# Spreading the MLA head transposes and attention-output transposes through the attention phases, and moving some PSUM evacuations to ScalarE

A Trainium2 kernel in raw Bass, reviewed for correctness before it was run.

## The reference

~~~python
import math
import jax, jax.numpy as jnp
from jax import lax
import numpy as np
D_MODEL = 1024
BATCH = 1
SEQ = 512
DEPTH = 1
MEM_LEN = 256
ROPE_THETA = 10000.0
RMS_EPS = 1e-6
Q_BLOCK = 128
MLA_HEADS = 8
MLA_NOPE = 64
MLA_ROPE = 32
MLA_V = 64
MLA_Q_RANK = 256
MLA_KV_RANK = 128
SWA_HEADS = 8
SWA_KV_HEADS = 2
SWA_HEAD_DIM = 64
SWA_WINDOW = 128
XA_HEADS = 4
XA_HEAD_DIM = 128
N_EXPERTS = 32
TOP_K = 4
D_EXPERT = 1024
SWIGLU_ALPHA = 1.702
SWIGLU_LIMIT = 7.0
MOE_BLOCK = 128
N_BRANCHES = 3
COL_MLA_Q = MLA_Q_RANK
COL_MLA_KV = MLA_KV_RANK
COL_MLA_KR = MLA_ROPE
COL_SWA_Q = SWA_HEADS * SWA_HEAD_DIM
COL_SWA_K = SWA_KV_HEADS * SWA_HEAD_DIM
COL_SWA_V = SWA_KV_HEADS * SWA_HEAD_DIM
COL_XA_Q = XA_HEADS * XA_HEAD_DIM
COL_GATES = N_BRANCHES * D_MODEL
IN_SPLITS = (
    COL_MLA_Q,
    COL_MLA_Q + COL_MLA_KV,
    COL_MLA_Q + COL_MLA_KV + COL_MLA_KR,
    COL_MLA_Q + COL_MLA_KV + COL_MLA_KR + COL_SWA_Q,
    COL_MLA_Q + COL_MLA_KV + COL_MLA_KR + COL_SWA_Q + COL_SWA_K,
    COL_MLA_Q + COL_MLA_KV + COL_MLA_KR + COL_SWA_Q + COL_SWA_K + COL_SWA_V,
    COL_MLA_Q + COL_MLA_KV + COL_MLA_KR + COL_SWA_Q + COL_SWA_K + COL_SWA_V + COL_XA_Q,
)
D_IN_PROJ = COL_MLA_Q + COL_MLA_KV + COL_MLA_KR + COL_SWA_Q + COL_SWA_K + COL_SWA_V + COL_XA_Q + COL_GATES
kernel_name = "hybrid_mla_swa_xattn_moe_layer"
def rms_norm(x, g):
    xf = x.astype(jnp.float32)
    y = xf * lax.rsqrt(jnp.mean(xf * xf, axis=-1, keepdims=True) + RMS_EPS)
    return (y * g.astype(jnp.float32)).astype(x.dtype)
def rope(x, positions):
    d = x.shape[-1]
    inv_freq = ROPE_THETA ** (-jnp.arange(0, d, 2, dtype=jnp.float32) / d)
    ang = positions.astype(jnp.float32)[..., None] * inv_freq
    cos = jnp.cos(ang)[:, :, None, :]
    sin = jnp.sin(ang)[:, :, None, :]
    xf = x.astype(jnp.float32)
    x1, x2 = xf[..., : d // 2], xf[..., d // 2:]
    out = jnp.concatenate([x1 * cos - x2 * sin, x2 * cos + x1 * sin], axis=-1)
    return out.astype(x.dtype)
def mla_attention(q, k, v):
    b, s, h, dq = q.shape
    dv = v.shape[-1]
    nb = s // Q_BLOCK
    scale = 1.0 / math.sqrt(dq)
    qb = q.reshape(b, nb, Q_BLOCK, h, dq).transpose(1, 0, 2, 3, 4)
    kpos = jnp.arange(s)
    def block(args):
        q_blk, start = args
        sc = jnp.einsum('bqhd,bkhd->bhqk', q_blk, k).astype(jnp.float32) * scale
        qpos = start + jnp.arange(Q_BLOCK)
        sc = jnp.where(kpos[None, :] <= qpos[:, None], sc, -jnp.inf)
        p = jax.nn.softmax(sc, axis=-1).astype(v.dtype)
        return jnp.einsum('bhqk,bkhd->bqhd', p, v)
    o = lax.map(block, (qb, jnp.arange(nb) * Q_BLOCK))
    return o.transpose(1, 0, 2, 3, 4).reshape(b, s, h * dv)
def swa_attention(q, k, v, sinks):
    b, s, hq, dh = q.shape
    hkv = k.shape[2]
    grp = hq // hkv
    w = SWA_WINDOW
    nb = s // w
    scale = 1.0 / math.sqrt(dh)
    qb = q.reshape(b, nb, w, hkv, grp, dh)
    kb = k.reshape(b, nb, w, hkv, dh)
    vb = v.reshape(b, nb, w, hkv, dh)
    zpad = jnp.zeros_like(kb[:, :1])
    kk = jnp.concatenate([jnp.concatenate([zpad, kb[:, :-1]], axis=1), kb], axis=2)
    vv = jnp.concatenate([jnp.concatenate([zpad, vb[:, :-1]], axis=1), vb], axis=2)
    sc = jnp.einsum('bnqhgd,bnkhd->bnhgqk', qb, kk).astype(jnp.float32) * scale
    qi = jnp.arange(w)[:, None]
    kj = jnp.arange(2 * w)[None, :]
    diff = qi + w - kj
    band = (diff >= 0) & (diff < w)
    blk_ok = (jnp.arange(nb)[:, None, None] > 0) | (kj >= w)[None]
    mask = band[None] & blk_ok
    sc = jnp.where(mask[None, :, None, None], sc, -jnp.inf)
    sink = jnp.broadcast_to(sinks.astype(jnp.float32).reshape(1, 1, hkv, grp, 1, 1),
                            sc.shape[:-1] + (1,))
    p = jax.nn.softmax(jnp.concatenate([sc, sink], axis=-1), axis=-1)[..., :-1]
    o = jnp.einsum('bnhgqk,bnkhd->bnqhgd', p.astype(v.dtype), vv)
    return o.reshape(b, s, hq * dh)
def cross_attention(q, km, vm):
    scale = 1.0 / math.sqrt(q.shape[-1])
    sc = jnp.einsum('bshd,bmhd->bhsm', q, km).astype(jnp.float32) * scale
    p = jax.nn.softmax(sc, axis=-1).astype(vm.dtype)
    o = jnp.einsum('bhsm,bmhd->bshd', p, vm)
    return o.reshape(q.shape[0], q.shape[1], -1)
def moe_ffn(xt, w_router, b_router, w_gate_up, b_gate_up, w_down, b_down):
    t, d = xt.shape
    tk = t * TOP_K
    logits = (xt @ w_router + b_router).astype(jnp.float32)
    top_vals, top_idx = lax.top_k(logits, TOP_K)
    gates = jax.nn.softmax(top_vals, axis=-1).astype(xt.dtype)
    flat_e = top_idx.reshape(-1)
    order = jnp.argsort(flat_e)
    sorted_e = flat_e[order]
    counts = jax.ops.segment_sum(jnp.ones((tk,), jnp.int32), flat_e, num_segments=N_EXPERTS)
    padded = ((counts + MOE_BLOCK - 1) // MOE_BLOCK) * MOE_BLOCK
    padded_end = jnp.cumsum(padded)
    padded_start = padded_end - padded
    group_start = jnp.cumsum(counts) - counts
    rank = jnp.arange(tk) - group_start[sorted_e]
    dest = padded_start[sorted_e] + rank
    n_blocks = -(-tk // MOE_BLOCK) + N_EXPERTS
    n_rows = n_blocks * MOE_BLOCK
    token_of_row = jnp.full((n_rows,), t, jnp.int32).at[dest].set((order // TOP_K).astype(jnp.int32))
    weight_of_row = jnp.zeros((n_rows,), xt.dtype).at[dest].set(gates.reshape(-1)[order])
    block_expert = jnp.clip(jnp.searchsorted(padded_end, jnp.arange(n_blocks) * MOE_BLOCK, side='right'),
                            0, N_EXPERTS - 1)
    xpad = jnp.concatenate([xt, jnp.zeros((1, d), xt.dtype)], axis=0)
    def expert_block(args):
        rows, e = args
        xb = xpad[rows]
        gu = xb @ w_gate_up[e] + b_gate_up[e]
        x_glu = jnp.minimum(gu[:, :D_EXPERT], SWIGLU_LIMIT)
        x_lin = jnp.clip(gu[:, D_EXPERT:], -SWIGLU_LIMIT, SWIGLU_LIMIT)
        hdn = x_glu * jax.nn.sigmoid(SWIGLU_ALPHA * x_glu) * (x_lin + 1.0)
        return hdn @ w_down[e] + b_down[e]
    y = lax.map(expert_block, (token_of_row.reshape(n_blocks, MOE_BLOCK), block_expert))
    y = y.reshape(n_rows, d) * weight_of_row[:, None]
    out = jnp.zeros((t + 1, d), xt.dtype).at[token_of_row].add(y)
    return out[:t]
def setup_inputs(seed: int = 0) -> dict:
    key = jax.random.key(seed)
    ks = jax.random.split(key, 32)
    f32 = jnp.float32
    def w(k, shape, fan_in):
        return jax.random.normal(k, shape, f32) * (fan_in ** -0.5)
    def gain(k, shape):
        return 1.0 + 0.05 * jax.random.normal(k, shape, f32)
    def bias(k, shape):
        return 0.01 * jax.random.normal(k, shape, f32)
    L = DEPTH
    return {
        "x": jax.random.normal(ks[0], (BATCH, SEQ, D_MODEL), f32),
        "mem": jax.random.normal(ks[1], (BATCH, MEM_LEN, D_MODEL), f32),
        "positions": jnp.broadcast_to(jnp.arange(SEQ, dtype=jnp.int32), (BATCH, SEQ)),
        "g_mix": gain(ks[2], (L, D_MODEL)),
        "w_in": w(ks[3], (L, D_MODEL, D_IN_PROJ), D_MODEL),
        "g_mla_q": gain(ks[4], (L, MLA_Q_RANK)),
        "w_mla_uq": w(ks[5], (L, MLA_Q_RANK, MLA_HEADS * (MLA_NOPE + MLA_ROPE)), MLA_Q_RANK),
        "g_mla_kv": gain(ks[6], (L, MLA_KV_RANK)),
        "w_mla_ukv": w(ks[7], (L, MLA_KV_RANK, MLA_HEADS * (MLA_NOPE + MLA_V)), MLA_KV_RANK),
        "w_mla_o": w(ks[8], (L, MLA_HEADS * MLA_V, D_MODEL), MLA_HEADS * MLA_V),
        "swa_sinks": 0.5 * jax.random.normal(ks[9], (L, SWA_HEADS), f32),
        "w_swa_o": w(ks[10], (L, SWA_HEADS * SWA_HEAD_DIM, D_MODEL), SWA_HEADS * SWA_HEAD_DIM),
        "g_mem": gain(ks[11], (L, D_MODEL)),
        "w_mem_kv": w(ks[12], (L, D_MODEL, 2 * XA_HEADS * XA_HEAD_DIM), D_MODEL),
        "w_xa_o": w(ks[13], (L, XA_HEADS * XA_HEAD_DIM, D_MODEL), XA_HEADS * XA_HEAD_DIM),
        "b_gate": bias(ks[14], (L, COL_GATES)),
        "w_out": w(ks[15], (L, D_MODEL, D_MODEL), D_MODEL),
        "g_ffn": gain(ks[16], (L, D_MODEL)),
        "w_router": w(ks[17], (L, D_MODEL, N_EXPERTS), D_MODEL),
        "b_router": bias(ks[18], (L, N_EXPERTS)),
        "w_gate_up": w(ks[19], (L, N_EXPERTS, D_MODEL, 2 * D_EXPERT), D_MODEL),
        "b_gate_up": bias(ks[20], (L, N_EXPERTS, 2 * D_EXPERT)),
        "w_down": w(ks[21], (L, N_EXPERTS, D_EXPERT, D_MODEL), D_EXPERT),
        "b_down": bias(ks[22], (L, N_EXPERTS, D_MODEL)),
        "g_final": gain(ks[23], (D_MODEL,)),
    }
def reference(x, mem, positions, g_mix, w_in, g_mla_q, w_mla_uq, g_mla_kv, w_mla_ukv, w_mla_o,
              swa_sinks, w_swa_o, g_mem, w_mem_kv, w_xa_o, b_gate, w_out, g_ffn,
              w_router, b_router, w_gate_up, b_gate_up, w_down, b_down, g_final):
    b, s, d = x.shape
    h = x
    for l in range(DEPTH):
        xn = rms_norm(h, g_mix[l])
        proj = xn @ w_in[l]
        cq, ckv, kr, qs, kswa, vswa, qx, gate_logits = jnp.split(proj, IN_SPLITS, axis=-1)
        q_mla = (rms_norm(cq, g_mla_q[l]) @ w_mla_uq[l]).reshape(b, s, MLA_HEADS, MLA_NOPE + MLA_ROPE)
        q_mla = jnp.concatenate([q_mla[..., :MLA_NOPE], rope(q_mla[..., MLA_NOPE:], positions)], axis=-1)
        kv_mla = (rms_norm(ckv, g_mla_kv[l]) @ w_mla_ukv[l]).reshape(b, s, MLA_HEADS, MLA_NOPE + MLA_V)
        k_rope = jnp.broadcast_to(rope(kr[:, :, None, :], positions), (b, s, MLA_HEADS, MLA_ROPE))
        k_mla = jnp.concatenate([kv_mla[..., :MLA_NOPE], k_rope], axis=-1)
        v_mla = kv_mla[..., MLA_NOPE:]
        out_mla = mla_attention(q_mla, k_mla, v_mla) @ w_mla_o[l]
        q_swa = rope(qs.reshape(b, s, SWA_HEADS, SWA_HEAD_DIM), positions)
        k_swa = rope(kswa.reshape(b, s, SWA_KV_HEADS, SWA_HEAD_DIM), positions)
        v_swa = vswa.reshape(b, s, SWA_KV_HEADS, SWA_HEAD_DIM)
        out_swa = swa_attention(q_swa, k_swa, v_swa, swa_sinks[l]) @ w_swa_o[l]
        kv_mem = rms_norm(mem, g_mem[l]) @ w_mem_kv[l]
        m = mem.shape[1]
        k_mem = kv_mem[..., : XA_HEADS * XA_HEAD_DIM].reshape(b, m, XA_HEADS, XA_HEAD_DIM)
        v_mem = kv_mem[..., XA_HEADS * XA_HEAD_DIM:].reshape(b, m, XA_HEADS, XA_HEAD_DIM)
        out_xa = cross_attention(qx.reshape(b, s, XA_HEADS, XA_HEAD_DIM), k_mem, v_mem) @ w_xa_o[l]
        gates = jax.nn.sigmoid((gate_logits + b_gate[l]).astype(jnp.float32)).astype(x.dtype)
        gates = gates.reshape(b, s, N_BRANCHES, d)
        merged = gates[:, :, 0] * out_mla + gates[:, :, 1] * out_swa + gates[:, :, 2] * out_xa
        h = h + merged @ w_out[l]
        hn = rms_norm(h, g_ffn[l]).reshape(b * s, d)
        h = h + moe_ffn(hn, w_router[l], b_router[l], w_gate_up[l], b_gate_up[l],
                        w_down[l], b_down[l]).reshape(b, s, d)
    return rms_norm(h, g_final)
_drawn_inputs = setup_inputs
def setup_inputs(seed=0):
    import zlib
    import numpy as np
    out = dict(_drawn_inputs(seed))
    spreads = {}
    factors = {'swa_sinks': 6.118, 'b_gate': 18.985, 'b_gate_up': 8.0, 'b_down': 8.0, 'g_mla_q': 3.635}
    for name, (base, spread) in spreads.items():
        noise = np.random.default_rng([zlib.crc32(name.encode()), seed]).standard_normal(out[name].shape)
        drawn = base * np.exp(spread * noise) if base else spread * noise
        out[name] = __import__('jax').numpy.asarray(drawn.astype(out[name].dtype))
    for name, factor in factors.items():
        out[name] = (out[name] * factor).astype(out[name].dtype)
    return out
~~~

## The kernel before

This version passed the check below.

Parts that the change does not touch are left out, as marked.

~~~python
from contextlib import ExitStack
import numpy as np
import concourse.bass as bass
from concourse import mybir
P = 128
ALU = mybir.AluOpType
ACT = mybir.ActivationFunctionType
AX = mybir.AxisListType
F32 = mybir.dt.float32
F32R = mybir.dt.float32r
BF16 = mybir.dt.bfloat16
I32 = mybir.dt.int32
U32 = mybir.dt.uint32
D = 1024
SEQ = 512
MEM = 256
T = SEQ // P
M = MEM // P
KT = D // P
EPS = 1e-6
THETA = 10000.0
MLA_H, NOPE, ROPE, VD = 8, 64, 32, 64
QK = NOPE + ROPE
QR, KVR = 256, 128
SWA_H, SWA_KV, SD = 8, 2, 64
GRP = SWA_H // SWA_KV
XA_H, XD = 4, 128
NE, TOPK, DE = 32, 4, 1024
ALPHA, LIMIT = 1.702, 7.0
HALF = DE // 2
CQ, CKV, CKR = 0, QR, QR + KVR
CQS = CKR + ROPE
CKS = CQS + SWA_H * SD
CVS = CKS + SWA_KV * SD
CQX = CVS + SWA_KV * SD
CG = CQX + XA_H * XD
NEG = -1e30
ROUND = 1.5 * 2.0 ** 23
TWO_PI = 2.0 * float(np.pi)
PI_A = 6.28125
PI_B = float(np.float32(TWO_PI - PI_A))
PI_C = float(TWO_PI - PI_A - PI_B)
PI_SAFE = 3.1415925
NOWHERE = float(2 ** 22)
MAX_OVER = 16
CH = 12
RING = 3
ERING = 4
RAW = 8
def make_plan():
    panels, chunks, steps = {}, [], []
    def panel(name, weight, col, n, kt, per, outs):
        ids = []
        for k0 in range(0, kt, per):
            ids.append(len(chunks))
            chunks.append((name, weight, col, n, k0, per))
        panels[name] = dict(ids=ids, per=per, n=n, outs=outs)
    def mm(name):
        p = panels[name]
        return [("mm", name, ci, oi) for ci in range(len(p["ids"])) for oi in range(len(p["outs"]))]
    HALVED = ["P1", "P2", "P3"] + [f"{g}{b}{hf}" for g in "GO" for b in range(2) for hf in range(2)]
    panel("MK", "w_mem_kv", 0, 512, KT, 4, [(m, 0, 512) for m in range(M)])
    panel("P0", "w_in", 0, CQS, KT, 4, [(t, 0, CQS) for t in range(T)])
    panel("MV", "w_mem_kv", 512, 512, KT, 4, [(m, 0, 512) for m in range(M)])
    panel("UQ", "w_mla_uq", 0, MLA_H * QK, QR // P, 2, [(t, h * 384, 384) for t in range(T) for h in range(2)])
    panel("UKV", "w_mla_ukv", 0, 1024, 1, 1, [(t, h * 512, 512) for t in range(T) for h in range(2)])
    panel("P1", "w_in", CQS, 512, KT, 4, [(t, 0, 512) for t in range(T)])
    panel("P2", "w_in", CKS, 256, KT, 8, [(t, 0, 256) for t in range(T)])
    panel("P3", "w_in", CQX, 512, KT, 4, [(t, 0, 512) for t in range(T)])
    outw = ["w_mla_o", "w_swa_o", "w_xa_o"]
    for b in range(3):
        for hf in range(2):
            panel(f"G{b}{hf}", "w_in", CG + b * D + hf * 512, 512, KT, 4, [(t, 0, 512) for t in range(T)])
            panel(f"O{b}{hf}", outw[b], hf * 512, 512, 4, 4, [(t, 0, 512) for t in range(T)])
    for hf in range(2):
        panel(f"W{hf}", "w_out", hf * 512, 512, KT, 4, [(t, 0, 512) for t in range(T)])
    units = [("mla", h, qt) for h in range(MLA_H) for qt in range(T)]
    units += [("swa", h, n) for h in range(SWA_H) for n in range(T)]
    units += [("xa", h, qt) for h in range(XA_H) for qt in range(T)]
    def attend(first, last, filler):
        filler = [x for s in filler for x in ([("begin", *s[1:]), s] if s[0] == "mm" and s[1] in HALVED else [s])]
        n = last - first + 2
        done = 0
        for i in range(n):
            if first + i < last:
                steps.append(("S", first + i))
            if i >= 1 and first + i - 1 < last:
                steps.append(("T", first + i - 1))
            if i >= 2:
                steps.append(("AV", first + i - 2))
            upto = len(filler) * (i + 1) // n
            steps.extend(filler[done:upto])
            done = upto
    steps += [("square", i) for i in range(M)] + [("norm", 0), ("split", 0)]
    steps += [("turn", "mem", m, r) for m in range(M) for r in range(2)]
    steps += [("square", M), ("square", M + 1), ("split", 1), ("square", M + 2), ("square", M + 3)]
    steps += [("norm", 1), ("split", 2)]
    steps += mm("MK")
    steps += [("turn", "x", t, r) for t in range(T) for r in range(2)]
    steps.append(("angles",))
    steps += mm("P0")
    steps.append(("norm", 2))
    steps += mm("MV")
    steps += [("turn", "kx", j) for j in range(2)]
    steps.append(("keys",))
    steps += [("turn", "c", t) for t in range(T)]
    steps += mm("UQ") + mm("UKV")
    steps += [("turn", "qm", h) for h in range(MLA_H)] + [("turn", "km", h) for h in range(MLA_H)]
    fill = mm("P1") + mm("P2") + [("turn", "qs", j) for j in range(GRP)] + mm("P3")
    fill += [("turn", "ks", 0)] + [("turn", "qx", h) for h in range(XA_H)]
    attend(0, 32, fill)
    steps += [("turn", "att", 0, t) for t in range(T)]
    attend(32, 64, mm("G00") + mm("O00") + mm("G01") + mm("O01"))
    steps += [("turn", "att", 1, t) for t in range(T)]
    attend(64, 80, mm("G10") + mm("O10") + mm("G11") + mm("O11"))
    steps += [("turn", "att", 2, t) for t in range(T)]
    steps += mm("G20") + mm("O20") + mm("G21") + mm("O21")
    steps += [("turn", "m", t, r) for t in range(T) for r in range(2)]
    w1 = mm("W1")
    steps += mm("W0")[:T] + [("late",)] + mm("W0")[T:] + w1[:T]
    for t in range(T):
        steps += [w1[T + t], ("gain", t)]
        if t >= 1:
            steps.append(("turn_h", t - 1))
        if t >= 2:
            steps.append(("logits", t - 2))
    steps += [("turn_h", T - 1), ("logits", T - 2), ("logits", T - 1)]
    plan, waiting_hi, waiting_lo = [], [], []
    for s in steps:
        plan.append(s)
        if s[0] in ("mm", "turn", "begin"):
            if waiting_hi:
                plan.append(("hi", *waiting_hi.pop(0)))
            if waiting_lo:
                lo = waiting_lo.pop(0)
                if lo:
                    plan.append(("lo", *lo))
        if s[0] == "mm":
            p = panels[s[1]]
            c = p["ids"][s[2]] + RING
            if s[3] == len(p["outs"]) - 1 and c < len(chunks):
                waiting_hi += [(c, 0), (c, 1)]
                waiting_lo += [None] * (1 + len(waiting_hi) - 2 - len(waiting_lo)) + [(c, 0), (c, 1)]
    assert not waiting_hi and not waiting_lo
    return panels, chunks, units, plan
def build_layer(nc, x, mem, positions, g_mix, w_in, g_mla_q, w_mla_uq, g_mla_kv, w_mla_ukv, w_mla_o,
                swa_sinks, w_swa_o, g_mem, w_mem_kv, w_xa_o, b_gate, w_out, g_ffn, w_router, b_router,
                w_gate_up, b_gate_up, w_down, b_down, g_final, out):
    panels, chunks, units, steps = make_plan()
    weights = dict(w_in=w_in, w_mem_kv=w_mem_kv, w_mla_uq=w_mla_uq, w_mla_ukv=w_mla_ukv,
                   w_mla_o=w_mla_o, w_swa_o=w_swa_o, w_xa_o=w_xa_o, w_out=w_out)
    NF = len(chunks)
    U = len(units)
    owner = []
    ticket_of = {}
    def ticket(key, who):
        ticket_of[key] = len(owner)
        owner.append(who)
    for s in steps:
        if s[0] == "turn":
            ticket(s, "v")
        if s[0] == "mm" and s[2] == 0:
            ticket(("out", s[1], s[3]), "a" if s[1][0] == "G" or s[1] in ("UKV",) else "v")
    for name in ("rank", "count", "GT", "ends"):
        ticket(name, "v")
    for t in range(T):
        for hf in range(2):
            ticket(("bias", t, hf), "v")
    xn_rows = nc.dram_tensor("xn_rows", [SEQ, D], F32, kind="Internal").ap()
    y_rows = nc.dram_tensor("y_rows", [SEQ * TOPK, D], F32, kind="Internal").ap()
    with ExitStack() as ctx:
        base = nc.sbuf_base
        base += (-base) % 64
        K = 1024
        def at(name, shape, dt, kb, extra=0):
            size = int(np.prod(shape[1:])) * (2 if dt == BF16 else 4)
            off = int(kb * K) + extra
            assert base + off + size <= nc.sbuf_top, (name, off, size)
            return nc.alloc_sbuf_tensor_at(name, shape, dt, offset=base + off)
        hi = [at(f"w_hi{i}", [P, 2048], F32R, kb) for i, kb in enumerate((0, 8, 16, 152))]
        lo = [at(f"w_lo{i}", [P, 2048], F32R, kb) for i, kb in enumerate((24, 32, 40, 120))]
        raw = at("w_raw", [P, RING, 2048], F32, 48)
# ... lines 183 to 191 left out
        ang_k = at("ang_k", [P, T, 48], F32, 133)
        qT = at("qT", [P, MLA_H, SEQ], F32, 104)
        kT = at("kT", [P, MLA_H, SEQ], F32, 120)
        attT_hi = at("attT_hi", [P, 4, SEQ], F32R, 104)
        attT_lo = at("attT_lo", [P, 4, SEQ], F32R, 112)
# ... lines 197 to 309 left out
        GT = at("GT", [3 * NE, SEQ], F32R, 132)
# ... lines 311 to 314 left out
        PA = [ctx.enter_context(nc.psum_tensor(f"PA{i}", [P, 512], F32)) for i in range(4)]
        SC = [ctx.enter_context(nc.psum_tensor(f"SC{i}", [P, 512], F32)) for i in range(2)]
        PTb = ctx.enter_context(nc.psum_tensor("PTb", [P, 512], F32))
        OB = ctx.enter_context(nc.psum_tensor("OB", [P, 512], F32))
        def sem(name):
            return ctx.enter_context(nc.semaphore(name))
# ... lines 321 to 358 left out
        NCONST = 12
        LATE = 8
        def unit_size(unit):
            kind, _, qt = unit
            if kind == "mla":
                return (qt + 1) * P, QK ** -0.5
            if kind == "swa":
                return (P if qt == 0 else 2 * P), SD ** -0.5
            return MEM, XD ** -0.5
        def freed(n):
            who = owner[n]
            return (free_v if who == "v" else free_a), sum(1 for w in owner[:n + 1] if w == who)
        def final_chunk(c):
            return c == panels[chunks[c][0]]["ids"][-1]
        def used_up(c):
            if final_chunk(c):
                name = chunks[c][0]
                return ticket_done, ticket_of[("out", name, len(panels[name]["outs"]) - 1)] + 1
            return used, sum(1 for d in range(c + 1) if not final_chunk(d))
        def turn_of(cc, after_another, before_another):
            if cc == 0 and after_another:
                return -2
            return cc + 1 if cc >= CH - 2 and before_another else cc
        def expert_slot(i, par):
            def slot(w):
                c = par * CH + w
                return c % RAW, i * (2 * CH // RAW) + (c // RAW + 1)
            return slot
        def further_slot(j):
            def slot(w):
                per_block = 2 if w % RAW < CH - RAW else 1
                return w % RAW, j * per_block + (NE * CH // RAW + w // RAW + 1)
            return slot
        NU = sum(1 for c in range(NF) if not final_chunk(c))
        def take(eng, key):
            n = ticket_of[key]
            if n >= 4:
                eng.wait_ge(*freed(n - 4))
            return PA[n % 4]
        def bank(key):
            return PA[ticket_of[key] % 4]
        def yk(t, k):
            m = k * T + t
            return yk_early[m // 2][:, m % 2, :] if k < TOPK - 1 else yk_last[:, t, :]
        block = ctx.enter_context(nc.Block())
        @block.sync
        def _(sp):
            def rows_load(i):
                src = mem[0, i * P:(i + 1) * P, :] if i < M else x[0, (i - M) * P:(i - M + 1) * P, :]
                sp.dma_start(rows[:, i, :], src).then_inc(rows_in[i], 16)
            def chunk_load(c):
                name, w, col, n, k0, per = chunks[c]
                src = weights[w][0, k0 * P:(k0 + per) * P, col:col + n].rearrange("(k p) n -> p k n", p=P)
                dst = raw[:, c % RING, 0:per * n].rearrange("p (k n) -> p k n", k=per)
                if c >= RING:
                    sp.wait_ge(lo_ready, c - RING + 1)
                sp.dma_start(dst, src).then_inc(raw_in[c % RING], 16)
            rows_load(0)
            rows_load(1)
            sp.dma_start(gmem_b[:, :], g_mem[0:1, :].to_broadcast([P, D])).then_inc(gmem_in, 16)
            chunk_load(0)
            rows_load(M)
            rows_load(M + 1)
# ... lines 422 to 432 left out
            sp.dma_start(gkv_b[:, :], g_mla_kv[0:1, :].to_broadcast([P, KVR])).then_inc(gkv_in, 16)
            for c in range(RING, panels["O21"]["ids"][0] + 1):
                chunk_load(c)
            sp.wait_ge(*used_up(panels["O20"]["ids"][0]))
            sp.dma_start(h[:, :, :], x[0].rearrange("(t p) d -> p t d", p=P)).then_inc(h_in, 16)
            chunk_load(panels["W0"]["ids"][0])
# ... lines 439 to 448 left out
            def expert_load(e, cc, slot):
# ... lines 450 to 457 left out
                else:
                    k0 = (cc - 8) * 2
                    src = w_down[0, bass.ds(e, 1), k0 * P:(k0 + 2) * P, :].rearrange("o (k p) n -> (o p) k n", p=P)
                    sp.dma_start(dst.rearrange("p (k n) -> p k n", k=2), src).then_inc(moe_in[slot], 32)
            def pair_order(first, last):
                order = [(0, 0)] if first else []
# ... lines 464 to 516 left out
        def _(pool):
# ... lines 518 to 541 left out
            done(pool.affine_select(out=below[:, :], in_=below[:, :], compare_op=ALU.is_gt, fill=0.0,
                                    base=0, pattern=[[1, P]], channel_multiplier=-1))
            pool.wait_ge(*freed(ticket_of[("out", "O21", T - 1)]))
            pool.iota(lanes_i[:, :], [[1, P]], channel_multiplier=0).then_inc(route_ready, 1)
            pool.iota(asg_i[:, :, :], [[P * TOPK, T], [0, TOPK]], base=1, channel_multiplier=TOPK).then_inc(route_ready, 1)
# ... lines 547 to 610 left out
        def _(act):
# ... lines 612 to 628 left out
            def angles():
# ... lines 630 to 633 left out
                act.wait_ge(bg_in, 32)
                act.activation(bg[:, :], bg_raw[:, :], ACT.Copy).then_inc(bg_hi, 1)
            roots = 0
            for s in steps:
# ... lines 638 to 646 left out
                elif s[0] == "norm":
                    roots += 1
                    act.wait_ge(var_done, roots)
                    a, b = ((0, M), (M, M + T), (8, 16))[s[1]]
                    act.activation(stat[:, a:b], stat[:, a:b], ACT.Sqrt).then_inc(root_done, 1)
                elif s[0] == "turn":
                    kind, n = s[1], ticket_of[s]
                    pb = bank(s)
                    if kind in ("mem", "x", "c", "att", "m"):
                        act.wait_ge(ticket_done, n + 1)
                        v = pb[:, :].rearrange("p (k n) -> p k n", n=P)
                        sc = 1.0
                        if kind == "mem":
                            dst = memT_hi[:, 4 * s[3]:4 * s[3] + 4, s[2] * P:(s[2] + 1) * P]
                        elif kind == "x":
                            dst = xT_hi[:, 4 * s[3]:4 * s[3] + 4, s[2] * P:(s[2] + 1) * P]
                        elif kind == "c":
                            dst, v = cT_hi[:, :, s[2] * P:(s[2] + 1) * P], v[:, 0:3, :]
                        elif kind == "att":
                            dst = attT_hi[:, :, s[3] * P:(s[3] + 1) * P]
                        else:
                            dst, sc = mT_hi[:, 4 * s[3]:4 * s[3] + 4, s[2] * P:(s[2] + 1) * P], 0.5
                        act.activation(dst, v, ACT.Copy, scale=sc).then_inc(part_hi, 1)
                elif s[0] == "mm":
                    _, name, ci, oi = s
                    p = panels[name]
                    last = ci == len(p["ids"]) - 1
                    key = ("out", name, oi)
                    if last and name == "P0":
                        act.wait_ge(ticket_done, ticket_of[key] + 1)
                        square(bank(key)[:, CQ:CQ + QR], 8 + oi)
                        square(bank(key)[:, CKV:CKV + KVR], 12 + oi)
                    elif last and name == "UKV":
                        t, half = oi // 2, oi % 2
                        act.wait_ge(ticket_done, ticket_of[key] + 1)
                        v = bank(key)[:, :].rearrange("p (h d) -> p h d", h=4)
                        act.activation(km[:, t, 4 * half:4 * half + 4, 0:NOPE], v[:, :, 0:NOPE], ACT.Copy).then_inc(row_k, 1)
                        act.activation(vm[:, t, 256 * half:256 * half + 256].rearrange("p (h d) -> p h d", h=4),
                                       v[:, :, NOPE:NOPE + VD], ACT.Copy).then_inc(free_a, 1)
                    elif last and name[0] == "G":
                        act.wait_ge(ticket_done, ticket_of[key] + 1)
                        b, hf = int(name[1]), int(name[2])
                        if (b, hf) != (0, 0):
                            prev = f"O{b}{hf - 1}" if hf else f"O{b - 1}1"
                            act.wait_ge(*freed(ticket_of[("out", prev, oi)]))
                        act.activation(gate[:, oi, :], bank(key)[:, :], ACT.Tanh, scale=0.5).then_inc(free_a, 1)
                elif s[0] == "S":
                    u = s[1]
# ... lines 695 to 706 left out
                elif s[0] == "late":
                    act.wait_ge(late_in, 16 * LATE)
                    act.activation(bb[:, :], bb_raw[:, :], ACT.Copy)
                    act.activation(bdn[:, :], bdn_raw[:, :], ACT.Copy).then_inc(biases_hi, 1)
                elif s[0] == "gain":
                    t = s[1]
# ... lines 713 to 716 left out
                elif s[0] == "turn_h":
                    t = s[1]
                    act.wait_ge(h_turned, 2 * t + 1)
                    act.activation(hgT[:, 0:4, t * P:(t + 1) * P],
                                   PTb[:, :].rearrange("p (k n) -> p k n", n=P), ACT.Copy).then_inc(hT_copied_a, 1)
                elif s[0] == "T":
                    u = s[1]
                    n, _ = unit_size(units[u])
                    act.wait_ge(t_done, u + 1)
                    if u >= 2:
                        act.wait_ge(av_done, u - 1)
                    act.activation(probsT[:, u % 2, 0:n], PTb[:, 0:n], ACT.Copy).then_inc(pt_done, 1)
            roots += 1
            act.wait_ge(var_done, roots)
# ... lines 731 to 733 left out
            for t in range(T):
                act.activation(hs[:, t, :], hs[:, t, :], ACT.Copy, scale=stat[:, 16 + t:17 + t]).then_inc(hs_ready, 1)
            for t in range(T):
                act.wait_ge(hs_ready, t + 1)
                act.dma_start(xn_rows[t * P:(t + 1) * P, :], hs[:, t, :]).then_inc(hs_stored, 16)
            def esplit(w, n, place):
                slot, (rs, loads) = w % ERING, place(w)
                act.wait_ge(moe_in[rs], loads * 32)
                act.wait_ge(used, n * CH + (NU + w - ERING + 1))
                act.activation(hi[slot][:, :], raw_moe[rs][:, :], ACT.Copy).then_inc(hi_ready, 1)
            act.wait_ge(sub_done, 1)
            act.activation(gk[:, :, :], gk[:, :, :], ACT.Exp).then_inc(gexp_done, 1)
# ... lines 746 to 752 left out
            def hidden_hi(half, n):
                act.wait_ge(ht_turned, n * 2 + half + 1)
                act.activation(hT_hi[:, 4 * half:4 * half + 4, :],
                               OB[:, :].rearrange("p (k n) -> p k n", n=P), ACT.Copy).then_inc(ht_hi, 1)
            def x_hi(par, r, n):
                act.wait_ge(xt_turned, n * 2 + r + 1)
                act.activation(exT_hi[:, par, 4 * r:4 * r + 4, :],
                               PTb[:, :].rearrange("p (k n) -> p k n", n=P), ACT.Copy).then_inc(xt_hi, 1)
            def y_copy(n, before_another):
                act.wait_ge(used, n * CH + (NU + turn_of(CH - 1, True, before_another) + 1))
                act.wait_ge(y_stored, n * 16 + 16)
                act.activation(y_sb[:, 0:512], SC[0][:, :], ACT.Copy).then_inc(y_ready, 1)
                act.activation(y_sb[:, 512:1024], SC[1][:, :], ACT.Copy).then_inc(y_ready, 1)
            def body(n, par, ahead, place, place_next=None):
                esplit(5, n, place)
# ... lines 768 to 790 left out
            x_hi(0, 1, 0)
            act.wait_ge(ticket_done, len(owner))
            esplit(3, 0, expert_slot(0, 0))
            esplit(4, 0, expert_slot(0, 0))
# ... lines 795 to 817 left out
        def _(pe):
# ... lines 819 to 836 left out
            def lhs_ready(name, oi):
# ... lines 838 to 848 left out
                pe.wait_ge(*freed(ticket_of[key]))
            def turn(s):
                kind = s[1]
                ps = take(pe, s)
# ... lines 853 to 893 left out
                elif kind == "m":
                    pe.wait_ge(*freed(ticket_of[("out", "O21", T - 1)]))
                    for j in range(4):
                        k = 4 * s[3] + j
                        last = pe.transpose(ps[:, j * P:(j + 1) * P], merged[:, s[2], k * P:(k + 1) * P], ident[:, :])
                last.then_inc(ticket_done, 1)
            def multiply(s):
                kind, name, ci, oi = s
# ... lines 902 to 924 left out
                if final:
                    last.then_inc(ticket_done, 1)
            def scores(u):
                kind, hh, qt = units[u]
# ... lines 929 to 933 left out
                if kind == "mla":
                    pe.wait_ge(*freed(ticket_of[("turn", "km", hh)]))
                    pe.matmul(ps[:, 0:n], qT[0:QK, hh, q], kT[0:QK, hh, 0:n], start=True, stop=True)
                    last = pe.matmul(ps[:, n - P:n], ident_h[:, :], mask_cur[:, :], start=False, stop=True,
                                     skip_group_check=True)
                elif kind == "swa":
                    g, j = hh // GRP, hh % GRP
                    r = slice(SD * g, SD * (g + 1))
                    pe.wait_ge(*freed(ticket_of[("turn", "ks", 0)]))
                    pe.matmul(ps[:, 0:n], qsT[r, j, q], ksT[r, (qt + 1) * P - n:(qt + 1) * P], start=True, stop=True)
                    if qt:
# ... lines 945 to 948 left out
                else:
                    pe.wait_ge(*freed(ticket_of[("turn", "qx", hh)]))
                    last = pe.matmul(ps[:, 0:n], qxT[:, hh, q], kxT[:, hh, :], start=True, stop=True)
                last.then_inc(s_done, 1)
# ... lines 953 to 1012 left out
            for t in range(T):
                for tb in range(t + 1):
                    last = pe.matmul(ps[:, t * NE:(t + 1) * NE], (below if tb == t else ones)[:, :], msk[:, tb, :],
                                     start=(tb == 0), stop=(tb == t))
            last.then_inc(ticket_done, 1)
            ps = take(pe, "count")
            for t in range(T):
                last = pe.matmul(ps[0:NE, 0:P], msk[:, t, :], ones[:, :], start=(t == 0), stop=(t == T - 1))
            last.then_inc(ticket_done, 1)
            def pick_sum(e, n):
                pe.wait_ge(pick_ready, n + 1)
# ... lines 1024 to 1106 left out
            for t in range(T):
                last = pe.transpose(ps[0:3 * NE, t * P:(t + 1) * P], gdense[:, t, :, :].rearrange("p a e -> p (a e)"),
                                    ident[:, :])
            last.then_inc(ticket_done, 1)
            pe.wait_ge(over_ready, 1)
            ps = take(pe, "ends")
            pe.matmul(ps[:, 0:NE], over[:, :], upto32[:, :], start=True, stop=True).then_inc(ticket_done, 1)
            pe.wait_ge(gt_ready, 1)
            pe.wait_ge(biases_ready, 1)
            for t in range(T):
                for hf in range(2):
                    ps = take(pe, ("bias", t, hf))
                    pe.matmul(ps[:, :], GT[:, t * P:(t + 1) * P], bdn[:, hf * 512:(hf + 1) * 512],
                              start=True, stop=True).then_inc(ticket_done, 1)
                if t % 2:
                    turn_x(t // 2, 0)
            pe.wait_ge(*freed(len(owner) - 1))
            pe.wait_ge(xt_ready, 2)
            gate_up(0, 0, 0, False)
# ... lines 1126 to 1143 left out
        def _(dve):
# ... lines 1145 to 1157 left out
            def rope(src, heads, half, freq, t, dst1, dst2, free, ready):
                s4 = src.rearrange("p h (a d) -> p h a d", a=2)
                n = heads * 2 * half
                A = ropeA[:, 0:n].rearrange("p (h a d) -> p h a d", h=heads, a=2)
                B = ropeB[:, 0:n].rearrange("p (h a d) -> p h a d", h=heads, a=2)
# ... lines 1163 to 1201 left out
            for s in steps:
# ... lines 1203 to 1241 left out
                elif s[0] == "turn":
                    kind, n = s[1], ticket_of[s]
                    pb = bank(s)
                    if kind in ("mem", "x", "c", "att", "m"):
                        n_part += 1
                        dve.wait_ge(part_hi, n_part)
                        v = pb[:, :].rearrange("p (k n) -> p k n", n=P)
                        if kind == "mem":
                            a, b = slice(4 * s[3], 4 * s[3] + 4), slice(s[2] * P, (s[2] + 1) * P)
                            dst, hp = memT_lo[:, a, b], memT_hi[:, a, b]
                        elif kind == "x":
                            a, b = slice(4 * s[3], 4 * s[3] + 4), slice(s[2] * P, (s[2] + 1) * P)
                            dst, hp = xT_lo[:, a, b], xT_hi[:, a, b]
                        elif kind == "c":
                            b = slice(s[2] * P, (s[2] + 1) * P)
                            dst, hp, v = cT_lo[:, :, b], cT_hi[:, :, b], v[:, 0:3, :]
                        elif kind == "att":
                            b = slice(s[3] * P, (s[3] + 1) * P)
                            dst, hp = attT_lo[:, :, b], attT_hi[:, :, b]
                        else:
                            a, b = slice(4 * s[3], 4 * s[3] + 4), slice(s[2] * P, (s[2] + 1) * P)
                            dst, hp = mT_lo[:, a, b], mT_hi[:, a, b]
                        if kind == "m":
                            dve.scalar_tensor_tensor(dst, v, 0.5, hp.bitcast(F32), ALU.mult, ALU.subtract).then_inc(free_v, 1)
                        else:
                            dve.tensor_tensor(dst, v, hp.bitcast(F32), ALU.subtract).then_inc(free_v, 1)
                    else:
                        dve.wait_ge(ticket_done, n + 1)
                        if kind == "kx":
                            dst, v = kxT[:, 2 * s[2]:2 * s[2] + 2, :], pb[:, :].rearrange("p (h n) -> p h n", h=2)
                        elif kind in ("qm", "km"):
                            dst, v = (qT if kind == "qm" else kT)[0:QK, s[2], :], pb[0:QK, :]
                        elif kind == "qs":
                            dst, v = qsT[:, s[2], :], pb[:, :]
                        elif kind == "ks":
                            dst, v = ksT[:, :], pb[:, :]
                        else:
                            dst, v = qxT[:, s[2], :], pb[:, :]
                        dve.tensor_copy(dst, v).then_inc(free_v, 1)
                elif s[0] == "mm":
                    _, name, ci, oi = s
                    p = panels[name]
                    final = ci == len(p["ids"]) - 1
                    key = ("out", name, oi)
                    ps = bank(key)
                    t = p["outs"][oi][0]
                    if name[0] == "G" and ci == 0 and oi == 0:
                        if gates_before is not None:
                            dve.wait_ge(*freed(ticket_of[("out", gates_before, T - 1)]))
                        gates_before = name
                        dve.tensor_scalar(sel[:, :], rowid[:, 0:1].to_broadcast([64, P]),
                                          float(int(name[1]) * 2 + int(name[2])), None, ALU.is_equal).then_inc(sel_ready, 1)
                    if final and name[0] != "G" and name != "UKV":
                        dve.wait_ge(ticket_done, ticket_of[key] + 1)
                        if name == "MK":
                            dve.tensor_copy(kmr[:, oi, :], ps[:, :]).then_inc(free_v, 1)
                        elif name == "MV":
                            dve.tensor_copy(vx[:, oi, :], ps[:, :]).then_inc(free_v, 1)
                        elif name == "P0":
                            n_sq += 2
# ... lines 1302 to 1307 left out
                        elif name == "UQ":
                            half = oi % 2
                            v = ps[:, 0:384].rearrange("p (h d) -> p h d", h=4)
                            q = qm[:, t, 4 * half:4 * half + 4, :]
                            link(dve.tensor_copy(q[:, :, 0:NOPE], v[:, :, 0:NOPE]))
                            rope(v[:, :, NOPE:QK], 4, ROPE // 2, 32, t, q[:, :, NOPE:NOPE + ROPE // 2],
                                 q[:, :, NOPE + ROPE // 2:QK], True, True)
                        elif name == "P1":
                            q = rowsB[:, t, :].rearrange("p (j g a d) -> p g j a d", j=GRP, g=SWA_KV, a=2)
# ... lines 1317 to 1325 left out
                        elif name == "P3":
                            dve.tensor_copy(rowsB[:, t, :], ps[:, :]).then_inc(free_v, 1)
                        elif name[0] == "O":
                            b, hf = int(name[1]), int(name[2])
                            dve.wait_ge(*freed(ticket_of[("out", f"G{b}{hf}", t)]))
                            m = merged[:, t, hf * 512:(hf + 1) * 512]
                            if b == 0:
                                dve.scalar_tensor_tensor(m, gate[:, t, :], 1.0, ps[:, :], ALU.add, ALU.mult).then_inc(free_v, 1)
                            else:
                                gated = (ropeA, ropeB)[t % 2]
                                link(dve.scalar_tensor_tensor(gated[:, :], gate[:, t, :], 1.0, ps[:, :], ALU.add, ALU.mult))
                                dve.tensor_tensor(m, m, gated[:, :], ALU.add).then_inc(free_v, 1)
                        elif name[0] == "W":
                            hf = int(name[1])
                            dve.wait_ge(h_in, 16)
                            m = h[:, t, hf * 512:(hf + 1) * 512]
                            dve.tensor_tensor(m, m, ps[:, :], ALU.add).then_inc(free_v, 1)
                elif s[0] == "S":
                    u = s[1]
# ... lines 1345 to 1369 left out
                elif s[0] == "AV":
# ... lines 1371 to 1380 left out
                    dve.wait_ge(av_done, u + 1)
                    dve.tensor_scalar(dst, OB[:, 0:width], r, None, ALU.mult).then_inc(o_done, 1)
            dve.wait_ge(sq_done, n_sq + T)
            roots += 1
# ... lines 1385 to 1412 left out
            link(dve.tensor_reduce(val_e[:, :, :], by_expert(tmp512), AX.X, ALU.add))
            dve.wait_ge(ticket_done, ticket_of["rank"] + 1)
            dve.wait_ge(mask_ready, 1)
            ins = dve.scalar_tensor_tensor(rank_e[:, :, :], bank("rank")[:, 0:T * NE].rearrange("p (t e) -> p t e", t=T),
                                           1.0, msk[:, :, :], ALU.add, ALU.mult)
            ins.then_inc(free_v, 1)
            dve.wait_ge(*freed(ticket_of["rank"]))
            dve.tensor_scalar(rank_e[:, :, :], rank_e[:, :, :], -1.0, None, ALU.add).then_inc(mask_ready, 1)
# ... lines 1421 to 1460 left out
            dve.tensor_copy(gdense[:, :, 1:3, :], gdense[:, :, 0:1, :].to_broadcast([P, T, 2, NE])).then_inc(gd_ready, 1)
            dve.wait_ge(ticket_done, ticket_of["count"] + 1)
            cnt = bank("count")[0:NE, 0:P]
            link(dve.tensor_scalar(over[:, :], cnt, float(P), None, ALU.is_gt))
# ... lines 1465 to 1468 left out
            dve.sem_inc(over_ready, 1)
            dve.wait_ge(ticket_done, ticket_of["GT"] + 1)
            link(dve.tensor_copy(GT[:, :], bank("GT")[0:3 * NE, :]))
            link(dve.tensor_tensor(GT[NE:2 * NE, :], bank("GT")[NE:2 * NE, :], GT[NE:2 * NE, :].bitcast(F32), ALU.subtract))
            dve.sem_inc(free_v, 1)
            dve.sem_inc(gt_ready, 1)
            dve.wait_ge(ticket_done, ticket_of["ends"] + 1)
            link(dve.tensor_copy(ends[:, :], bank("ends")[:, 0:NE]))
            dve.sem_inc(free_v, 1)
# ... lines 1478 to 1528 left out
            for t in range(T):
                for hf in range(2):
                    key = ("bias", t, hf)
                    dve.wait_ge(ticket_done, ticket_of[key] + 1)
                    m = h[:, t, hf * 512:(hf + 1) * 512]
                    dve.tensor_tensor(m, m, bank(key)[:, :], ALU.add).then_inc(free_v, 1)
                if t % 2:
                    x_lo(0, t // 2, 0)
# ... lines 1537 to 1594 left out
_INS = ["x", "mem", "positions", "g_mix", "w_in", "g_mla_q", "w_mla_uq", "g_mla_kv", "w_mla_ukv", "w_mla_o",
        "swa_sinks", "w_swa_o", "g_mem", "w_mem_kv", "w_xa_o", "b_gate", "w_out", "g_ffn", "w_router",
        "b_router", "w_gate_up", "b_gate_up", "w_down", "b_down", "g_final"]
def kernel(**inputs):
# ... lines 1599 to 1604 left out
    for name in _INS:
        a = _np.ascontiguousarray(inputs[name])
        arrays[f"in_{name}"] = a
        args.append(nc.dram_tensor(f"in_{name}", a.shape, _mybir.dt.from_np(a.dtype), kind="ExternalInput").ap())
    out = nc.dram_tensor("out", (1, SEQ, D), F32, kind="ExternalOutput").ap()
# ... lines 1610 to 1613 left out
~~~

## The change

The change shortens the serial stretches around attention. Only head 0's query and key transposes stay ahead of the MLA units. The other heads' transposes are woven into the filler work of that phase, and the `att` transposes become filler of the next phase, or follow `G20`. Filler is now paced by weight, one for a transpose and three for each matmul half, and ScalarE takes over the copies of the `qs`, `ks` and `qx` transposes through a shared `turned` helper.

~~~diff
--- before.py
+++ after.py
@@ -46,8 +46,9 @@
 CH = 12
 RING = 3
 ERING = 4
 RAW = 8
+BY_SCALAR = ("qs", "ks", "qx")
 def make_plan():
     panels, chunks, steps = {}, [], []
     def panel(name, weight, col, n, kt, per, outs):
         ids = []
@@ -80,16 +81,17 @@
     def attend(first, last, filler):
         filler = [x for s in filler for x in ([("begin", *s[1:]), s] if s[0] == "mm" and s[1] in HALVED else [s])]
         n = last - first + 2
         done = 0
+        reached = [sum(1 if s[0] == "turn" else 3 for s in filler[:j + 1]) for j in range(len(filler))]
         for i in range(n):
             if first + i < last:
                 steps.append(("S", first + i))
             if i >= 1 and first + i - 1 < last:
                 steps.append(("T", first + i - 1))
             if i >= 2:
                 steps.append(("AV", first + i - 2))
-            upto = len(filler) * (i + 1) // n
+            upto = sum(1 for c in reached if c <= reached[-1] * (i + 1) // n)
             steps.extend(filler[done:upto])
             done = upto
     steps += [("square", i) for i in range(M)] + [("norm", 0), ("split", 0)]
     steps += [("turn", "mem", m, r) for m in range(M) for r in range(2)]
@@ -104,18 +106,17 @@
     steps += [("turn", "kx", j) for j in range(2)]
     steps.append(("keys",))
     steps += [("turn", "c", t) for t in range(T)]
     steps += mm("UQ") + mm("UKV")
-    steps += [("turn", "qm", h) for h in range(MLA_H)] + [("turn", "km", h) for h in range(MLA_H)]
+    steps += [("turn", kind, 0) for kind in ("qm", "km")]
     fill = mm("P1") + mm("P2") + [("turn", "qs", j) for j in range(GRP)] + mm("P3")
     fill += [("turn", "ks", 0)] + [("turn", "qx", h) for h in range(XA_H)]
+    fill = [x for h in range(1, MLA_H) for x in [("turn", "qm", h), ("turn", "km", h), *fill[h - 1:h]]] + fill[MLA_H - 1:]
     attend(0, 32, fill)
-    steps += [("turn", "att", 0, t) for t in range(T)]
-    attend(32, 64, mm("G00") + mm("O00") + mm("G01") + mm("O01"))
-    steps += [("turn", "att", 1, t) for t in range(T)]
-    attend(64, 80, mm("G10") + mm("O10") + mm("G11") + mm("O11"))
-    steps += [("turn", "att", 2, t) for t in range(T)]
-    steps += mm("G20") + mm("O20") + mm("G21") + mm("O21")
+    attend(32, 64, [("turn", "att", 0, t) for t in range(T)] + mm("G00") + mm("O00") + mm("G01") + mm("O01"))
+    attend(64, 80, [("turn", "att", 1, t) for t in range(T)] + mm("G10") + mm("O10") + mm("G11") + mm("O11"))
+    steps += mm("G20") + [("turn", "att", 2, t) for t in range(T)]
+    steps += mm("O20") + mm("G21") + mm("O21")
     steps += [("turn", "m", t, r) for t in range(T) for r in range(2)]
     w1 = mm("W1")
     steps += mm("W0")[:T] + [("late",)] + mm("W0")[T:] + w1[:T]
     for t in range(T):
@@ -157,9 +158,9 @@
         ticket_of[key] = len(owner)
         owner.append(who)
     for s in steps:
         if s[0] == "turn":
-            ticket(s, "v")
+            ticket(s, "a" if s[1] in BY_SCALAR else "v")
         if s[0] == "mm" and s[2] == 0:
             ticket(("out", s[1], s[3]), "a" if s[1][0] == "G" or s[1] in ("UKV",) else "v")
     for name in ("rank", "count", "GT", "ends"):
         ticket(name, "v")
@@ -396,8 +397,15 @@
                 eng.wait_ge(*freed(n - 4))
             return PA[n % 4]
         def bank(key):
             return PA[ticket_of[key] % 4]
+        def turned(s):
+            kind, i, pb = s[1], s[2], bank(s)
+            if kind == "kx":
+                return kxT[:, 2 * i:2 * i + 2, :], pb[:, :].rearrange("p (h n) -> p h n", h=2)
+            if kind in ("qm", "km"):
+                return (qT if kind == "qm" else kT)[0:QK, i, :], pb[0:QK, :]
+            return {"qs": qsT[:, i, :], "ks": ksT[:, :], "qx": qxT[:, i % XA_H, :]}[kind], pb[:, :]
         def yk(t, k):
             m = k * T + t
             return yk_early[m // 2][:, m % 2, :] if k < TOPK - 1 else yk_last[:, t, :]
         block = ctx.enter_context(nc.Block())
@@ -666,8 +674,11 @@
                             dst = attT_hi[:, :, s[3] * P:(s[3] + 1) * P]
                         else:
                             dst, sc = mT_hi[:, 4 * s[3]:4 * s[3] + 4, s[2] * P:(s[2] + 1) * P], 0.5
                         act.activation(dst, v, ACT.Copy, scale=sc).then_inc(part_hi, 1)
+                    elif kind in BY_SCALAR:
+                        act.wait_ge(ticket_done, n + 1)
+                        act.activation(*turned(s), ACT.Copy).then_inc(free_a, 1)
                 elif s[0] == "mm":
                     _, name, ci, oi = s
                     p = panels[name]
                     last = ci == len(p["ids"]) - 1
@@ -1264,21 +1275,11 @@
                         if kind == "m":
                             dve.scalar_tensor_tensor(dst, v, 0.5, hp.bitcast(F32), ALU.mult, ALU.subtract).then_inc(free_v, 1)
                         else:
                             dve.tensor_tensor(dst, v, hp.bitcast(F32), ALU.subtract).then_inc(free_v, 1)
-                    else:
+                    elif kind not in BY_SCALAR:
                         dve.wait_ge(ticket_done, n + 1)
-                        if kind == "kx":
-                            dst, v = kxT[:, 2 * s[2]:2 * s[2] + 2, :], pb[:, :].rearrange("p (h n) -> p h n", h=2)
-                        elif kind in ("qm", "km"):
-                            dst, v = (qT if kind == "qm" else kT)[0:QK, s[2], :], pb[0:QK, :]
-                        elif kind == "qs":
-                            dst, v = qsT[:, s[2], :], pb[:, :]
-                        elif kind == "ks":
-                            dst, v = ksT[:, :], pb[:, :]
-                        else:
-                            dst, v = qxT[:, s[2], :], pb[:, :]
-                        dve.tensor_copy(dst, v).then_inc(free_v, 1)
+                        dve.tensor_copy(*turned(s)).then_inc(free_v, 1)
                 elif s[0] == "mm":
                     _, name, ci, oi = s
                     p = panels[name]
                     final = ci == len(p["ids"]) - 1
~~~

## The check

The check is the build for the chip, then a run in the instruction-level simulator with its race detector on. The run must end, and the outputs must be finite and agree with the reference within bounds. The ways it can end:

A. it passes
B. a data race: two accesses to the same memory (SBUF, PSUM or DRAM) that nothing orders, a PSUM bank conflict among them
C. a semaphore race: a wait that different increments can meet, or an increment or clear that is not ordered with a wait and can change what the wait sees
D. deadlock or hang: instructions wait on each other for ever, whether the build finds the cycle, the simulator stops, or the run times out
E. NaN or inf turns up in an output or on the way
F. wrong values: finite, but they differ from the reference by more than the check allows
G. a read of memory that was never written or still holds another tile's data, or an access out of bounds
H. the build refuses the kernel: no space, an operand or instruction that the hardware rules do not allow, or a check of the builder such as low-precision accumulation
I. the chip stops the program with an error

## The review, before the run

**PA banks and their tickets (most risk).** Each turn and each matmul output takes a ticket at its first use and lives in `PA[n % 4]`. PE waits in `take` on `freed(n - 4)`, which is a count of frees by the owner. The readers wait on `ticket_done >= n + 1`. Both are plain counters, so they mean what they say only if tickets complete and are freed in the order in which they were taken.

`panel("P1", ..., KT, 4, ...)` has two chunks, and `mm` runs all four outputs of chunk 0 before chunk 1. Output 0 therefore holds its ticket until chunk 1. Formerly the four P1 outputs were consecutive tickets and filled exactly four banks. The new `fill` comprehension puts a `qm` and a `km` turn in front of each of the first seven P1 steps.

With r counted from the ticket of `qm` 1, the tickets are:
- r0 qm1, r1 km1, r2 P1 out 0
- r3 qm2, r4 km2, r5 P1 out 1
- r6 qm3, r7 km3, r8 P1 out 2

All are owned by "v". Let D be `ticket_done` and F be `free_v`, each relative to its value before r0.

1. PE does qm1 and km1, so D=2. DVE copies both, so F=2. P1 out 0 starts and completes nothing.
2. PE does qm2 and km2, so D=4. DVE's qm2 needs D>=4, so F=3. DVE's km2 needs D>=5 and waits.
3. P1 out 1 (r5) needs F>=2 and proceeds.
4. qm3 (r6) needs F>=3, intended as "P1 out 0 freed". The free of qm2 meets it instead. PE transposes into bank r2 mod 4, over the open P1 partial sum. D=5, DVE copies km2, F=4.
5. km3 (r7) needs F>=4 and proceeds. D=6.
6. P1 out 2 (r8) needs `freed(r4)`, that is F>=5. The next free is DVE's copy of qm3, which needs D>=7. D is 6, and the next increment lies behind PE's blocked `take`.

PE waits for DVE and DVE waits for PE. No other visible code moves either counter here: a P1 step with `ci == 0` does not reach `last.then_inc(ticket_done, 1)`, and DVE frees a P1 output only when `final`. Even without the stop, P1 output 0 would already be lost.

**Does the pacing avoid this?** No. The 20 matmul steps weigh 6 each with `begin`, plus 23 turns, giving 143 over 34 iterations. qm3, km3 and the third `begin` reach 17, 18 and 21, and all are issued at i=4 (143*5//34 = 21). Pacing moves S, T and AV steps but never the ticket order.

**Turn before its scores.** `km` h is reached at 8h-6, and units of head h begin at i=4h, when at least 16h is already issued. PE order is right there, so this is not an extra deadlock.

**attT over qT (both at 104 KB).** The `att` 0 turns follow every MLA score in PE order. ACT writes `attT_hi` only after `ticket_done`. Safe.

**Attention rows rewritten by the next phase.** For units 32 to 64 the filler weighs 148, and 148//34 = 4 issues all four `att` turns at i=0. The first AV comes at i=2 and writes `att_swa`, not the `att_mla` that these turns read; `gate`, which lies over `att_mla`, is written only after a G00 output's `ticket_done`, which stands behind the `att` turns on PE. For units 64 to 80, 148//18 = 8, also enough. Safe in that order.

**attT reuse.** `att` 1 follows the O01 matmuls on PE and `att` 2 follows O11. Safe.

**ScalarE copies.** `qs`, `ks` and `qx` are owned by "a", wait on `ticket_done`, and increment `free_a` exactly once. DVE skips them through `elif kind not in BY_SCALAR`. The scores wait through `freed`, which now selects `free_a`. `turned` keeps all indices in range. Shapes and dtypes are unchanged.

**Races before the stop.** The clobbering write and the P1 partial sum are both on PE, in order. Each other reused bank up to r7 has been copied before its rewrite. A check on open accumulation groups could object to the qm3 transpose first; that is the main alternative.

Least trust: the woven `fill` list against the four-bank ticket ring.

Chances: A 2%, B 2%, C 1%, D 87%, E 0.5%, F 3%, G 1%, H 3%, I 0.5%.

Forecast: D

## The result

The version deadlocked.

~~~text
DeadlockException: Deadlock detected!
simulate(): machine quiescent with 19 timeline(s) still parked — deadlock:
  core 0 I-1008: parked on SemWait { wait: SyncWait { sync_type: semaphore, id: 128, ant_name: Some("free_v"), wait_mode: sem_ge_imm, wait_value: Some(98), wait_reg: None }, receive_overhead_ns: 35 }
  core 0 I-1009: parked on DeviceAcquire { device: Engine { engine: Pool, component: WAIT_STAGE }, role: OTHER, parts: DeviceParts { mask: 65535, mode: 0 } }
  core 0 I-1010: parked on DeviceAcquire { device: Engine { engine: Pool, component: WAIT_STAGE }, role: OTHER, parts: DeviceParts { mask: 65535, mode: 0 } }
  core 0 I-1011: parked on DeviceAcquire { device: Engine { engine: Pool, component: WAIT_STAGE }, role: OTHER, parts: DeviceParts { mask: 65535, mode: 0 } }
  core 0 I-1012: parked on DeviceAcquire { device: Engine { engine: Pool, component: WAIT_STAGE }, role: OTHER, parts: DeviceParts { mask: 65535, mode: 0 } }
  core 0 I-1014: parked on DeviceAcquire { device: Engine { engine: Pool, component: WAIT_STAGE }, role: OTHER, parts: DeviceParts { mask: 65535, mode: 0 } }
  core 0 I-1015: parked on DeviceAcquire { device: Engine { engine: Pool, component: WAIT_STAGE }, role: OTHER, parts: DeviceParts { mask: 65535, mode: 0 } }
  core 0 I-1016: parked on DeviceAcquire { device: Engine { engine: Pool, component: WAIT_STAGE }, role: OTHER, parts: DeviceParts { mask: 65535, mode: 0 } }
  core 0 I-1017: parked on DeviceAcquire { device: Engine { engine: Pool, component: WAIT_STAGE }, role: OTHER, parts: DeviceParts { mask: 65535, mode: 0 } }
  core 0 I-1344: parked on SemWait { wait: SyncWait { sync_type: semaphore, id: 143, ant_name: Some("nm_done"), wait_mode: sem_ge_imm, wait_value: Some(4), wait_reg: None }, receive_overhead_ns: 4 }
  core 0 I-244: parked on SemWait { wait: SyncWait { sync_type: semaphore, id: 125, ant_name: Some("lo_ready"), wait_mode: sem_ge_imm, wait_value: Some(12), wait_reg: None }, receive_overhead_ns: 0 }
  core 0 I-3168: parked on SemWait { wait: SyncWait { sync_type: semaphore, id: 144, ant_name: Some("exp_done"), wait_mode: sem_ge_imm, wait_value: Some(4), wait_reg: None }, receive_overhead_ns: 12 }
  core 0 I-7847: parked on SemWait { wait: SyncWait { sync_type: semaphore, id: 127, ant_name: Some("ticket_done"), wait_mode: sem_ge_imm, wait_value: Some(49), wait_reg: None }, receive_overhead_ns: 7 }
  core 0 I-7849: parked on DeviceAcquire { device: Engine { engine: DVE, component: WAIT_STAGE }, role: OTHER, parts: DeviceParts { mask: 65535, mode: 0 } }
[cut]
~~~

## The repair

A later version passed the same check. Against the failing version:

~~~diff
--- before.py
+++ after.py
@@ -101,27 +101,27 @@
     steps += [("turn", "x", t, r) for t in range(T) for r in range(2)]
     steps.append(("angles",))
     steps += mm("P0")
     steps.append(("norm", 2))
     steps += mm("MV")
     steps += [("turn", "kx", j) for j in range(2)]
     steps.append(("keys",))
     steps += [("turn", "c", t) for t in range(T)]
     steps += mm("UQ") + mm("UKV")
-    steps += [("turn", kind, 0) for kind in ("qm", "km")]
+    steps += [("turn", "qm", h) for h in range(MLA_H)] + [("turn", "km", h) for h in range(MLA_H)]
     fill = mm("P1") + mm("P2") + [("turn", "qs", j) for j in range(GRP)] + mm("P3")
     fill += [("turn", "ks", 0)] + [("turn", "qx", h) for h in range(XA_H)]
-    fill = [x for h in range(1, MLA_H) for x in [("turn", "qm", h), ("turn", "km", h), *fill[h - 1:h]]] + fill[MLA_H - 1:]
     attend(0, 32, fill)
-    attend(32, 64, [("turn", "att", 0, t) for t in range(T)] + mm("G00") + mm("O00") + mm("G01") + mm("O01"))
+    steps += [("turn", "att", 0, t) for t in range(T)]
+    attend(32, 64, mm("G00") + mm("O00") + mm("G01") + mm("O01"))
     attend(64, 80, [("turn", "att", 1, t) for t in range(T)] + mm("G10") + mm("O10") + mm("G11") + mm("O11"))
-    steps += mm("G20") + [("turn", "att", 2, t) for t in range(T)]
-    steps += mm("O20") + mm("G21") + mm("O21")
+    steps += [("turn", "att", 2, t) for t in range(T)]
+    steps += mm("G20") + mm("O20") + mm("G21") + mm("O21")
     steps += [("turn", "m", t, r) for t in range(T) for r in range(2)]
     w1 = mm("W1")
     steps += mm("W0")[:T] + [("late",)] + mm("W0")[T:] + w1[:T]
     for t in range(T):
         steps += [w1[T + t], ("gain", t)]
         if t >= 1:
             steps.append(("turn_h", t - 1))
         if t >= 2:
             steps.append(("logits", t - 2))
~~~

## Why

**Ticket numbers.** Each turn, and each matmul output at its first chunk, takes a ticket in step order.

| Steps | Tickets |
|---|---|
| `mem` turns | 0–3 |
| MK | 4–5 |
| `x` turns | 6–13 |
| P0 | 14–17 |
| MV | 18–19 |
| `kx` | 20–21 |
| `c` | 22–25 |
| UQ | 26–33 |
| UKV | 34–41 |
| `qm` 0, `km` 0 | 42, 43 |
| `qm` 1, `km` 1, P1 output 0 | 44, 45, 46 |
| `qm` 2, `km` 2, P1 output 1 | 47, 48, 49 |
| `qm` 3 | 50 |

The woven `fill` line puts P1 output 0 ahead of `qm` 2. P1 has two chunks, and `if final:` lets only the second one raise `ticket_done`. So ticket 46 stays open while later tickets complete. After `km` 2 the counter stands at 48: tickets 0–45, plus 47 and 48. DVE's copy of `km` 2 waits for `n + 1` = 49. That is the tool's `ticket_done` with `wait_value: Some(49)`.

**Code order.** The filler weighs 143 over 34 iterations, so the limits for i = 0 to 4 are 4, 8, 12, 16 and 21. This gives:
- i=2: S2, T1, AV0, `qm` 2, `km` 2
- i=3: S3, T2, AV1, `begin`, P1 output 1
- i=4: S4, T3, AV2, `qm` 3, `km` 3, `begin`

On DVE the copy of `km` 2 stands before its S3 work. On PE T3 stands before `qm` 3, the next step that raises `ticket_done`.

**The cycle.**
- DVE is parked at the copy of `km` 2 and needs a 49th completion.
- The next one is PE's `qm` 3. PE is parked before it on `exp_done` 4, the exponential of unit 3.
- ACT is parked on `nm_done` 4, the row maximum of unit 3. That is DVE work in S3, behind the copy.

The lines holding the `nm_done` and `exp_done` waits are left out. That they belong to unit 3 is read from the values and from `act.wait_ge(t_done, u + 1)`. Which engine holds each wait, and what each counts, is read from the semaphore names and from the instruction ids, which rise in the order of the engine blocks (I-1344 for ACT, I-3168 for PE, I-7847 for DVE).

The other parked waits shown are consequences. Pool's `free_v` 98 is exactly `freed` of the last O21 output. `lo_ready` 12 is the load of chunk 14, waiting for chunk 11's split, which is scheduled only after P1's first chunk.

**The repair.** The lines that matter restore all `qm` and `km` turns before `attend(0, 32, fill)` and delete the woven `fill` line. P1's four outputs are then four consecutive tickets, one per PA bank, and complete in ticket order. Each counter value again means the ticket it is compared with. This is a cure: the wait that nothing could meet can now be met, and no check was loosened.

The repair keeps `BY_SCALAR`, `turned`, the weighted pacing, and the `att` 1 turns as filler, and it passes, so none of these is a fault by itself. Pacing set which attention steps stand between `km` 2 and `qm` 3, and so where the cycle closed; it did not set the ticket order.

The repair also moves the `att` 0 and `att` 2 turns back out. Neither takes a ticket between the chunks of an open panel, and the stop comes well before either. They have no part in this deadlock.

**Not settled.** No run isolates the woven line or the two `att` moves. Whether those moves alone would pass is not run. Without the waits at T3 and AV2, `qm` 3 would have met its bank wait through the free of `qm` 2 and overwritten P1 output 0's partial sum. That is also not run.

## On a chip

A chip would hang too: the three waits are ordinary semaphore waits in in-order engine streams, and the instructions that would meet them stand behind these same waits. This rests on the code, and on the Trainium skill's page "Debugging Trainium Hangs", which lists an unsatisfiable set of semaphore waits among the causes of kernel hangs.

## The review in hindsight

The forecast and the cause were right. The deciding step was numbering the tickets: P1 output 0 stays open across two chunks, and the review wrote "DVE's km2 needs D>=5 and waits". With r0 = 44 that is 49, the value in the tool's message.

The flaw is the next link. Step 4 lets PE go on to `qm` 3: "The free of qm2 meets it instead." It checked only PE's bank wait and left out the attention steps between. The review computed that `qm` 3 is issued at i=4, but did not write out that iteration: S4, T3, AV2, then `qm` 3. T3 needs unit 3's probabilities, and DVE's part of S3 stands behind the `km` 2 copy. So the cycle has three engines and closes earlier than the two-engine one described, which put DVE at the copy of `qm` 3 (51) and PE at the bank wait for P1 output 2.

The remark "No other visible code moves either counter here" was true. It did not ask what else could stop PE before it reached the step that moves the counter.

## What to carry to other kernels

When ring slots are tracked by plain counters, a wait for count n+1 means "ticket n is done" for every n only if tickets complete in the order they were taken. Before weaving steps into a multi-chunk accumulation, number the tickets and find each one that stays open past a later one. Then write the merged step order per engine, including the work that the filler is woven into, and check whether the next increment lies behind a wait on the engine that needs it, and whether another ticket's increment can meet a slot's wait while that slot is still open.
